# A change to a kernel

A Trainium2 kernel in raw Bass. Each change is traced through the code before it is run; then its result is given, and at the end why.

## The inputs

From the reference program:

~~~python
D_MODEL = 2048
BATCH = 1
SEQ = 256
DEPTH = 1
ALPHA = (2.0 * DEPTH) ** 0.25
BETA = (8.0 * DEPTH) ** -0.25
LN_EPS = 1e-5
RMS_EPS = 1e-5
SSD_D_INNER = 2 * D_MODEL
SSD_HEAD_DIM = 64
SSD_N_HEADS = SSD_D_INNER // SSD_HEAD_DIM
SSD_N_GROUPS = 8
SSD_HEADS_PER_GROUP = SSD_N_HEADS // SSD_N_GROUPS
SSD_D_STATE = 128
SSD_CONV_W = 4
SSD_CONV_DIM = SSD_D_INNER + 2 * SSD_N_GROUPS * SSD_D_STATE
SSD_CHUNK = 128
GLA_N_HEADS = 4
GLA_D_KEY = D_MODEL // 2
GLA_D_VALUE = D_MODEL
GLA_HEAD_K = GLA_D_KEY // GLA_N_HEADS
GLA_HEAD_V = GLA_D_VALUE // GLA_N_HEADS
GLA_GATE_RANK = 16
GLA_GATE_NORMALIZER = 16.0
GLA_CHUNK = 64
D_FF = 4 * D_MODEL
IN_SPLIT_SIZES = (SSD_D_INNER, SSD_CONV_DIM, SSD_N_HEADS, GLA_D_KEY, GLA_D_KEY, GLA_D_VALUE, GLA_D_VALUE, GLA_GATE_RANK, D_MODEL, D_MODEL)
D_IN_PROJ = SSD_D_INNER + SSD_CONV_DIM + SSD_N_HEADS + 2 * GLA_D_KEY + 2 * GLA_D_VALUE + GLA_GATE_RANK + 2 * D_MODEL
_first_inputs = first_inputs
DEPTH_2 = 2
GRID_W = 64
def setup_inputs(seed=0):
    out = dict(first_inputs(seed))
    for name, value in second_inputs(seed + 1).items():
        if name != "x":
            out[name + "_2"] = value
    return out
def setup_inputs(seed=0):
    import zlib
    import numpy as np
    out = dict(_drawn_inputs(seed))
    spreads = {}
    factors = {'norm_pre_2': 4.485,
     'norm_post_2': 6.879,
     'a_q_norm_2': 8.0,
     'a_k_norm_2': 8.0,
     'b_q_norm_2': 8.0,
     'b_kv_norm_2': 8.0,
     'c_rpb_2': 8.0}
    for name, (base, spread) in spreads.items():
        noise = np.random.default_rng([zlib.crc32(name.encode()), seed]).standard_normal(out[name].shape)
        drawn = base * np.exp(spread * noise) if base else spread * noise
        out[name] = __import__('jax').numpy.asarray(drawn.astype(out[name].dtype))
    for name, factor in factors.items():
        out[name] = (out[name] * factor).astype(out[name].dtype)
    return out
~~~

## The kernel

This version passes the check below. Parts that the changes do not touch are left out, as marked.

~~~python
from contextlib import ExitStack
import numpy as np
import concourse.bass as bass
import concourse.mybir as mybir
F32 = mybir.dt.float32
F32R = mybir.dt.float32r
ALU = mybir.AluOpType
ACT = mybir.ActivationFunctionType
AX = mybir.AxisListType.X
P = 128
S = 256
NT = S // P
D = 2048
KT = D // P
QK = 2
BLK = 512
NB = D // BLK
RAW_RING = 4
SPLIT_RING = 8
AHEAD = 4
DRAIN, STORE = 3, 5
# ... lines 22 to 28 stand in the diff
CONV_W = 4
CONV_T = 6
WARM, WARM_ON = 8, 14
# ... lines 32 to 45 left out
LAYERS = 2
HD = 128
A_H, A_KV, B_H, C_H = 8, 2, 4, 4
# ... lines 49 to 66 left out
C2_G = C2_V + C_H * HD
N_IN2 = C2_G + C_H * HD
# ... lines 69 to 72 left out
HB = SSD_HG // 2
DEC_PARTS = tuple((t, hb) for t in range(NT) for hb in range(2))
CONV_BANK = (4, 5, 6)
# ... lines 76 to 88 stand in the diff
    def __init__(self, nc, ctx, name, values, step=1):
        self.sem = ctx.enter_context(nc.semaphore(name))
        self.name, self.step, self.n = name, step, 0
        self.table = values.get(name)
# ... lines 93 to 98 left out
        key = key if isinstance(key, tuple) else (key,)
# ... lines 100 to 113 left out
        self.pieces = max(1, kts // QK)
        self.per = min(QK, kts)
        self.last = first + self.pieces - 1
        self.order, self.tiles = list(range(self.pieces)), None
        self.before, self.ends, self.flush = [], False, False
        self.halved, self.own, self.turns = {}, None, {}
# ... lines 120 to 128 left out
def in_turn(blocks):
# ... lines 130 to 133 left out
    last = None
    for b in blocks:
        for q in range(b.pieces):
# ... lines 137 to 139 left out
            last = name
# ... lines 141 to 146 left out
class Beside:
    def __init__(self, stages, sides):
        self.stages, self.coming, self.running = stages, list(sides), []
    def reach(self, p, every):
# ... lines 151 to 153 left out
        for one in list(self.running):
            while one[1] <= p:
                after = next(one[2], "over")
                if after == "over":
                    self.running.remove(one)
                    break
                one[1] = p + every if after is None else one[0] + after
    def finish(self):
        for one in self.running:
# ... lines 163 to 168 stand in the diff
    return ap.rearrange("p a b -> p (a b)")
def rows(ap):
# ... lines 171 to 173 left out
def tokens(t):
    return slice(t * P, (t + 1) * P)
# ... lines 176 to 181 left out
def schedule(i):
# ... lines 183 to 189 left out
    def edge_of(n, last):
        left = HALVED
        for b in reversed(last):
            b.own = n
            for q in range(b.pieces - 1, -1, -1):
                if left:
                    b.halved[q] = ("end", n)
# ... lines 197 to 208 stand in the diff
    w_dt, w_gk = weight_at(w_in, COL_DT, SSD_H), weight_at(w_in, COL_GK, GLA_R)
    into(COL_BC).before = [("start",)]
# ... lines 211 to 224 left out
    at = SSD_FIRST + SSD_G * SSD_PACE
# ... lines 226 to 232 left out
        b.tiles = upper
# ... lines 234 to 259 left out
    for l in range(LAYERS):
# ... lines 261 to 265 left out
        begin = b.first
# ... lines 267 to 300 left out
    sides.sort(key=lambda one: one[0])
    return blocks, sides
def emit(nc, ctx, values, i, out):
# ... lines 304 to 318 left out
    x_hi = sb("x_hi", [P, 2 * KT, S], F32R)
    x_lo = sb("x_lo", [P, 2 * KT, S], F32R)
    drained = sb("stage", [P, 2, NT, BLK])
    arena = sb("arena", [P, 14080])
    ident = sb("ident", [P, P])
    columns = sb("columns", [P, LAYERS, KT])
    bank = [ctx.enter_context(nc.psum_tensor(f"bank{b}", [P, BLK], F32)) for b in range(8)]
    class Room:
        def __init__(self, at=0):
# ... lines 328 to 360 left out
    load = [tally(f"load{n}", 16) for n in range(4)]
# ... lines 362 to 367 left out
    xr_in = [tally(f"xr{j}_in", 16) for j in range(NB)]
# ... lines 369 to 377 left out
    turned = stage("turned")
# ... lines 379 to 381 left out
    edge = stage("edge")
# ... lines 383 to 385 left out
    post = stage("post", "act dve")
# ... lines 387 to 435 left out
    dk, last = room(2, 2 * NT), room(2, 2 * NT)
# ... lines 437 to 447 left out
    total = room(NT, D)
    ln_g, ln_b = room(D), room(D)
    stats, mean_var = room(NT, 6 * NB), room(NT, 2)
# ... lines 451 to 463 left out
    xr, post_g, sq2, root = room(NT, D), room(D), room(NT, NB), room(2, 1)
    hts = [ht_early, room(HT_RING, BLK)]
# ... lines 466 to 505 left out
    ga, la, lu, nu = Grouped(), Latents(), LatentUnit(), Neighbour()
    def tensor():
        pe = nc.tensor
        def turn(b, source, n=4):
            for k in range(n):
                op = pe.transpose(bank[b][:, k * P:(k + 1) * P], source[:, k * P:(k + 1) * P], ident[:, :])
            return op
# ... lines 513 to 563 left out
        def ssd_group(g):
# ... lines 565 to 583 left out
            pe.transpose(bank[4][:, S:S + P], cv[:, 4, 0:P], ident[:, :]).then_inc(*ssd.pe("bt", g))
# ... lines 585 to 605 left out
            if g < SSD_UPPER:
                yield SSD_STEP["out"]
                pe.wait_ge(*ssd.dve["out", g])
                for t in range(NT):
                    turn(5 + t, xt[:, t, :]).then_inc(*ssd.pe("out", g, t))
# ... lines 611 to 618 stand in the diff
        def gla_head(h):
            yield GLA_STEP["gk"]
# ... lines 621 to 626 left out
            for t in range(NT):
                op = pe.matmul(bank[4][:, t * GLA_K:(t + 1) * GLA_K], lowt[0:GLA_R + 1, tokens(t)],
# ... lines 629 to 672 left out
        def turn_heads_o():
            for n in range(NB):
                for t in range(NT):
                    k = 2 * n + t
                    yield 3 + 3 * n + t
                    pe.wait_ge(*load[n]["heads_o", n])
                    pe.wait_ge(*(merge.dve["o_lo", k - 4] if k >= 4 else gla.dve["normed", GLA_H - 1, NT - 1]))
# ... lines 680 to 691 stand in the diff
                yield at
                for t in range(NT):
# ... lines 694 to 696 left out
                    turn(6 + t, x[:, t, :], tiles).then_inc(*unit.pe("latent", l, n, t))
        def turn_heads(key, source, banks, width, heads):
            for hh in range(heads):
                for t in range(NT):
                    op = pe.transpose(bank[banks[hh // 2]][0:width, (hh % 2) * S + t * P:(hh % 2) * S + (t + 1) * P],
                                      source(hh, t), ident[:, :])
            op.then_inc(*unit.pe(*key))
        def attend(key, at, parts, value, probs, pt, gate):
            yield at
            pe.wait_ge(*unit.act["kt", *key])
            for t in range(NT):
                for hh in range(UNIT_H):
                    o_ = bank[4 + 2 * t + hh // 2][:, (hh % 2) * S:(hh % 2 + 1) * S]
                    for n, (qf, kf) in enumerate(parts):
                        op = pe.matmul(o_, qf(hh)[:, tokens(t)], kf(hh), start=(n == 0), stop=(n == len(parts) - 1))
                op.then_inc(*unit.pe("scores", *key, t))
            def turn_probs(t):
                pe.wait_ge(*unit.act["exp", *key, t, 3])
                for hh in range(UNIT_H):
                    for kt in range(NT):
                        at = ((hh % 2) * NT + kt) * P
                        op = pe.transpose(bank[4 + hh // 2][:, at:at + P], probs[t][:, hh, kt * P:(kt + 1) * P],
                                          ident[:, :])
                op.then_inc(*unit.pe("turned_probs", *key, t))
            def times_values(t):
                pe.wait_ge(*unit.act["pt", *key, t])
                for hh in range(UNIT_H):
                    for kt in range(NT):
                        op = pe.matmul(bank[6 + t][:, hh * HD:(hh + 1) * HD], pt[:, hh, kt * P:(kt + 1) * P],
                                       value(hh, kt), start=(kt == 0), stop=(kt == NT - 1))
                op.then_inc(*unit.pe("values", *key, t))
            yield at + ATTEND["turn0"]
            turn_probs(0)
            yield at + ATTEND["values0"]
            pe.wait_ge(*unit.act["exp", *key, 1, 3])
            times_values(0)
            pe.wait_ge(*unit.act["pt", *key, 0])
            turn_probs(1)
            yield at + ATTEND["values1"]
            times_values(1)
            yield at + ATTEND["out"]
            for t in range(NT):
                pe.wait_ge(*unit.dve["gated", *key, t])
                turn(6 + t, gate[:, t, :]).then_inc(*unit.pe("turned_out", *key, t))
# ... lines 741 to 749 left out
        def latent_unit(l):
# ... lines 751 to 760 left out
            yield from attend(key, UNIT_STEP["scores"],
                              [(lambda h: lu.qt[:, h, :], lambda h: lu.kt[:, h, :]),
                               (lambda h: lu.qpe[:, h, :], lambda h: lu.kpe[:, 0, :])],
                              lambda h, kt: lu.kv[:, kt, h * 2 * HD + HD:(h + 1) * 2 * HD], lu.probs, lu.pt, lu.gate)
        def neighbour(l):
            key = (l, "c", 0)
            yield UNIT_STEP["turn2"]
# ... lines 768 to 774 stand in the diff
                  "edge": nothing, "skew": nothing, "latents": latents, "grouped": grouped,
                  "latent_unit": latent_unit, "neighbour": neighbour, "post_begins": nothing}
        def result(b):
            if b.kind == "gla_branch":
                j = b.info[0]
                for t in range(NT):
                    if j:
                        pe.wait_ge(*merge.dve["lo", j - 1, t])
                    pe.wait_ge(*merge.dve["merged", j, t])
                    turn(6 + t, merged[:, b.half, t, :]).then_inc(*merge.pe("turned", j, t))
            if b.kind == "hidden":
                f, j = b.info
                for t in range(NT):
                    if f or j:
                        pe.wait_ge(*hidden.dve["lo", *((f, j - 1) if j else (f - 1, NB - 1)), t])
                    pe.wait_ge(*drain_dve[b.number])
                    turn(6 + t, hid[:, b.half, t, :]).then_inc(*hidden.pe("turned", f, j, t))
        def factor_ready(b, q, ts):
            k = q * QK // 4
# ... lines 794 to 801 stand in the diff
                    pe.wait_ge(*merge.dve["lo", k, 1])
                if what[0] == "down":
                    pe.wait_ge(*hidden.dve["lo", what[1], k, 1])
# ... lines 805 to 808 left out
            if b.kind == "ssd_branch" and b.info[0] == 0:
                k = 2 * b.order[q]
                if k < KT and k % 4 == 0:
                    pe.wait_ge(*ssd.dve["lo", k // 4, NT - 1])
                if k >= KT and k % 4 == 0:
                    pe.wait_ge(*turned.dve["lo", 2 * (k - KT) // 4 + 1])
# ... lines 815 to 818 left out
        def stream():
            beside = Beside(stages, sides)
# ... lines 821 to 829 stand in the diff
                            pass
                    if b.number >= 2:
                        pe.wait_ge(*drained_by(blocks[b.number - 2]))
                if b.kind == "shared_in":
                    shared_columns(b, q)
                    beside.reach(p, b.every)
                    continue
                factor_ready(b, q, ts)
                if ts[0] == 0:
# ... lines 839 to 863 left out
    def scalar():
        act = nc.scalar
        A = act.activation
# ... lines 867 to 873 left out
        def high(b, x0, t, n=4):
            full = bank[b][:, 0:n * P].rearrange("p (k n) -> p k n", k=n)
            return A(x_hi[:, x0:x0 + n, tokens(t)], full, ACT.Copy)
# ... lines 877 to 917 left out
        def ssd_group(g):
# ... lines 919 to 959 left out
            for t, hb in DEC_PARTS:
                some = dec[:, t, hb * HB:(hb + 1) * HB, :]
# ... lines 962 to 979 left out
            for t in range(NT):
                act.wait_ge(*ssd.pe["x", g, t])
                A(xt[:, t, :], bank[5 + t][:, :], ACT.Copy).then_inc(*ssd.act("xt", g, t))
            yield SSD_STEP["y"]
            act.wait_ge(*ssd.pe["state", g])
            A(prev, bank[7][:, :], ACT.Copy).then_inc(*ssd.act("prev", g))
# ... lines 986 to 991 left out
            if g < SSD_UPPER:
                for t in range(NT):
                    act.wait_ge(*ssd.pe["out", g, t])
                    high(5 + t, KT + 4 * g, t).then_inc(*ssd.act("hi", g, t))
# ... lines 996 to 998 left out
        def turned_lower():
# ... lines 1000 to 1006 left out
            all_stored(start_of["dram", "proj", COL_GATE])
            gate_of(s_gate, s_grow, 0, 0)
# ... lines 1009 to 1016 stand in the diff
                    high(7, 4 * n, t).then_inc(*turned.act("hi", m))
                if n + 2 < 4:
                    act.wait_ge(*turned.pe["turned", 2 * n + 1])
                    fetch(n + 2)
        def gla_begin():
# ... lines 1022 to 1024 left out
            act.wait_ge(*turned.dve["ones"])
# ... lines 1026 to 1034 left out
        def gla_head(h):
# ... lines 1036 to 1043 left out
            A(flat(e2), flat(e2), ACT.Exp, scale=-1.0).then_inc(*gla.act("exp", h))
            act.wait_ge(*gla.dve["u", h])
            A(flat(gk), flat(e3), ACT.Ln).then_inc(*gla.act("ln", h))
# ... lines 1047 to 1081 left out
        def turn_heads_o():
# ... lines 1083 to 1088 left out
            begin = start_of["ssd_branch", NB - 1].first
            for n in range(NB):
                for t in range(NT):
# ... lines 1092 to 1094 left out
                    act.wait_ge(*summed[begin + 2 * n + 1])
                    high(4 + k % 4, 4 * n, t).then_inc(*merge.act("o_hi", k))
        def gate_of(gate, grow, j, which):
            at = COL_GATE + which * D + j * BLK
            act.dma_start(gate, proj[:, :, at:at + BLK]).then_inc(*mix_in[which](j))
            act.dma_start(grow, row_of(i["gate_bias"][0, which][j * BLK:(j + 1) * BLK], BLK)).then_inc(
                *mix_in[which](j))
        def sigmoid(gate, which, j):
            for t in range(NT):
                act.wait_ge(*merge.dve["gate", which, j, t])
                A(gate[:, t, :], gate[:, t, :], ACT.Sigmoid).then_inc(*merge.act("gate", which, j, t))
# ... lines 1106 to 1111 left out
        def sum_begins(n):
            if n == 0:
# ... lines 1114 to 1116 left out
                for c in range(NB):
                    yield
                    cols = slice(c * BLK, (c + 1) * BLK)
                    act.dma_start(total[:, :, cols], rows(i["x"][0])[:, :, cols]).then_inc(*total_in("total"))
                yield
# ... lines 1122 to 1130 stand in the diff
        def norm_weights(n):
            if n == 0:
# ... lines 1133 to 1139 stand in the diff
                yield
        def edge_stage(n):
            def squares(t, j):
                act.wait_ge(*edge.dve["sum", n, j, t])
                act.wait_ge(*post.act.now)
                A(junk[:, t * BLK:(t + 1) * BLK], total[:, t, j * BLK:(j + 1) * BLK], ACT.Square,
# ... lines 1146 to 1168 stand in the diff
            if n:
                act.wait_ge(*edge.act.now)
            A(spare, ident[:, 0:1], ACT.Sqrt).then_inc(*edge.act("ready", n))
# ... lines 1172 to 1217 left out
        def latents(l):
            act.dma_start(la.gq, row_of(i["b_q_norm_2"][l], B_QL)).then_inc(*load[0]("latents", l))
            act.dma_start(la.gkv, row_of(i["b_kv_norm_2"][l], B_KVL)).then_inc(*load[0]("latents", l))
            for n, at in ((1, 0), (0, 8)):
                x, _, w, tiles = la.parts[n]
# ... lines 1223 to 1244 left out
        def attend(key, at, probs, pt, scale, of_bias, gate, gate_col, x0):
            yield at
            def exponentials(t):
                act.wait_ge(*unit.dve["max", *key, t])
                for hh in range(UNIT_H):
                    src = (probs[t][:, hh, :] if of_bias
                           else bank[4 + 2 * t + hh // 2][:, (hh % 2) * S:(hh % 2 + 1) * S])
                    factor = 1.0 if of_bias else scale if scale else small[:, 4, t * UNIT_H + hh:t * UNIT_H + hh + 1]
                    A(probs[t][:, hh, :], src, ACT.Exp, bias=small[:, t, hh:hh + 1], scale=factor,
                      accum_out=small[:, 2 + t, hh:hh + 1]).then_inc(*unit.act("exp", *key, t, hh))
            def take_probs(t):
                act.wait_ge(*unit.pe["turned_probs", *key, t])
                for n in range(2):
                    A(pt[:, 2 * n:2 * n + 2, :], bank[4 + n][:, :].rearrange("p (h n) -> p h n", h=2),
                      ACT.Copy).then_inc(*unit.act("pt", *key, t))
            yield at + ATTEND["exp"]
            exponentials(0)
            exponentials(1)
            yield at + ATTEND["turn0"]
            fetch_gate(key, gate, gate_col)
            take_probs(0)
            yield at + ATTEND["values0"]
            act.wait_ge(*unit.pe["values", *key, 0])
            take_probs(1)
            act.wait_ge(*gate_in[key])
            for t in range(NT):
                A(gate[:, t, :], gate[:, t, :], ACT.Silu).then_inc(*unit.act("gate", *key, t))
            yield at + ATTEND["out"]
            for t in range(NT):
                act.wait_ge(*unit.pe["turned_out", *key, t])
                high(6 + t, x0, t).then_inc(*unit.act("out_hi", *key, t))
# ... lines 1276 to 1306 left out
        def latent_unit(l):
# ... lines 1308 to 1322 left out
            out_of_banks(("k", *key), lu.kt, (6, 7), HD)
            yield from attend(key, UNIT_STEP["scores"], lu.probs, lu.pt, QW ** -0.5, False, lu.gate, C2_BG, KT + A_H)
        def neighbour(l):
# ... lines 1326 to 1328 left out
            for to, at in ((nu.q, C2_Q), (nu.k, C2_K), (nu.v, C2_V)):
                all_stored(start_of["dram", "proj2", at, l])
                act.dma_start(to, proj2[:, :, at:at + UW]).then_inc(*load[0]("unit", *key))
# ... lines 1332 to 1338 stand in the diff
            yield
        stages = {"start": at_start, "shared": ssd_shared, "ssd": ssd_group, "lower": turned_lower,
# ... lines 1341 to 1343 left out
        def scaled(b):
            if b.kind == "latent_in" or b.info[0] == "proj2":
                act.wait_ge(*edge.act["root", 1 + b.info[-1], "hs"])
                return {"scale": hs[:, 0, :]}
            return {}
        def result(b):
            before = store_before(b)
            if b.kind == "shared_in":
                act.wait_ge(*summed[b.last])
                A(drained[0:b.n, b.half, 0, 0:S], bank[2 * b.half][0:b.n, 0:S], ACT.Copy).then_inc(
                    *drain_act(b.number))
            if b.kind == "dram":
                act.wait_ge(*summed[b.last])
                if before:
                    act.wait_ge(*sent_off(before))
                    if before.kind == "shared_in":
                        act.wait_ge(*shared.pe["dt"])
                A(drained[:, b.half, 0, 0:b.n], bank[2 * b.half][:, 0:b.n], ACT.Copy, **scaled(b)).then_inc(
                    *drain_act(b.number))
            if b.kind == "latent_in":
                n, l = b.info
                act.wait_ge(*summed[b.last])
# ... lines 1366 to 1431 left out
    def vector():
        dve = nc.vector
        TT, STT, TS = dve.tensor_tensor, dve.scalar_tensor_tensor, dve.tensor_scalar
# ... lines 1435 to 1439 left out
        def lower(b, x0, t, n=4):
            full = bank[b][:, 0:n * P].rearrange("p (k n) -> p k n", k=n)
            return TT(x_lo[:, x0:x0 + n, tokens(t)], full, x_hi[:, x0:x0 + n, tokens(t)].bitcast(F32), ALU.subtract)
# ... lines 1443 to 1476 left out
            dve.tensor_copy(flat(columns[:, :, :]), bank[6][:, P:P + LAYERS * KT]).then_inc(*shared.dve("columns"))
# ... lines 1478 to 1493 left out
        def ssd_group(g):
# ... lines 1495 to 1525 left out
            for t, hb in DEC_PARTS:
                some = dec[:, t, hb * HB:(hb + 1) * HB, :]
# ... lines 1528 to 1564 left out
            TT(xt[:, 1, :], xt[:, 1, :], yo, ALU.add).then_inc(*ssd.dve("both", g))
# ... lines 1566 to 1570 left out
            dve.wait_ge(*ssd.act["root", g])
            dve.wait_ge(*load[1]["ssd", g])
            for t in range(NT):
                op = STT(xt[:, t, :], xt[:, t, :], ysum[:, t, :], nw, ALU.mult, ALU.mult)
            op.then_inc(*ssd.dve("out", g))
            if g < SSD_UPPER:
                yield SSD_STEP["out"]
                for t in range(NT):
                    dve.wait_ge(*ssd.act["hi", g, t])
                    lower(5 + t, KT + 4 * g, t).then_inc(*ssd.dve("lo", g, t))
# ... lines 1581 to 1588 stand in the diff
            dve.wait_ge(*ssd.dve["out", SSD_G - 1])
            dve.wait_ge(*ssd.pe["off", SSD_G - 1])
            dve.wait_ge(*side_out["heads_y", SSD_G - 1])
            dve.memset(lowt[0:GLA_R + 1, :], 1.0).then_inc(*turned.dve("ones"))
            dve.memset(att, 0.0).then_inc(*gla.dve("zeros"))
            yield
        def gla_head(h):
# ... lines 1596 to 1605 left out
            STT(flat(e2), flat(e1), -1.0, flat(e1), ALU.mult, ALU.max).then_inc(*gla.dve("abs", h))
            dve.wait_ge(*gla.act["exp", h])
            TS(flat(e3), flat(e2), 1.0, None, ALU.add).then_inc(*gla.dve("u", h))
            dve.wait_ge(*gla.dve.now)
            STT(flat(e2), flat(e3), -1.0, flat(e2), ALU.add, ALU.subtract).then_inc(*gla.dve("rest", h))
# ... lines 1611 to 1615 left out
            TT(flat(gk), flat(gk), flat(e2), ALU.subtract).then_inc(*gla.dve("log", h))
            dve.wait_ge(*gla.dve.now)
            STT(flat(gk), x, 0.0, flat(gk), ALU.min, ALU.subtract).then_inc(*gla.dve("gk", h))
# ... lines 1619 to 1621 left out
            dve.tensor_copy(last, ends).then_inc(*gla.dve("last", h))
# ... lines 1623 to 1642 left out
            for half in range(2):
                part = part_of(half)
# ... lines 1645 to 1664 left out
        def turn_heads_o():
            for n in range(NB):
                for t in range(NT):
# ... lines 1668 to 1670 left out
                    lower(4 + k % 4, 4 * n, t).then_inc(*merge.dve("o_lo", k))
        def sigmoid(gate, grow, which, j):
            dve.wait_ge(*mix_in[which][j])
            for t in range(NT):
                TT(gate[:, t, :], gate[:, t, :], grow, ALU.add).then_inc(*merge.dve("gate", which, j, t))
        def edge_stage(n):
            ends = [b for b in blocks if b.own == n]
            def taken(b, t):
                j = b.info[1]
                dve.wait_ge(*(summed[b.last] if t else tail[b.number]))
                dve.wait_ge(*drain_dve.now)
                some = total[:, t, j * BLK:(j + 1) * BLK]
                TT(some, bank[2 * b.half + t][:, :], some, ALU.add).then_inc(*edge.dve("sum", n, j, t))
            def statistics(t):
                dve.wait_ge(*edge.dve["sum", n, NB - 1, t])
                dve.bn_stats(stats[:, t, 6 * (NB - 1):], total[:, t, (NB - 1) * BLK:]).then_inc(
                    *edge.dve("stats", n, t))
            def mean(t):
                if n < 2:
                    dve.wait_ge(*edge.dve["stats", n, t])
                    dve.bn_aggr(mean_var[:, t, :], stats[:, t, :]).then_inc(*edge.dve("mean_var", n, t))
                    dve.wait_ge(*edge.dve.now)
                    r = mean_var[:, t, 1:2]
                    root_of(edge, (n, t), r, r, 1, 1e-5)
                else:
                    dve.wait_ge(*post.act["square", n - 2, NB - 1, t])
                    dve.tensor_reduce(root[:, t, :], sq2[:, t, :], AX, ALU.add).then_inc(*edge.dve("squares", n, t))
                    dve.wait_ge(*edge.dve.now)
                    root_of(edge, (n, t), root[:, t, :], root[:, t, :], D, 1e-6)
            def gain(j, t):
# ... lines 1701 to 1729 stand in the diff
                mean(0)
                chunk(0)
                chunk(1)
# ... lines 1733 to 1798 left out
            if n == 2:
                gain(NB - 1, 1)
            chunk(7)
# ... lines 1802 to 1804 left out
            if n:
                yield 8
                for t in range(NT):
                    dve.wait_ge(*edge.act["square", n, t])
# ... lines 1809 to 1815 stand in the diff
        def latents(l):
            for n, at in ((1, 0), (0, 8)):
                x, g, w, tiles = la.parts[n]
# ... lines 1819 to 1824 left out
                for t in range(NT):
                    dve.wait_ge(*unit.act["root", l, "latent", n, t])
                    STT(x[:, t, :], x[:, t, :], la.sq[:, 2 * n + t, :], g, ALU.mult, ALU.mult).then_inc(
                        *unit.dve("latent", l, n, t))
                yield at + (4 if n else 2)
                for t in range(NT):
                    dve.wait_ge(*unit.act["latent_hi", l, n, t])
                    lower(6 + t, KT + 8 + 4 * n, t, tiles).then_inc(*unit.dve("latent_lo", l, n, t))
        def rope(x, heads, n, cos, sin, tmp, done):
            split = lambda a: a.rearrange("p h (b s e) -> p h b s e", b=2, s=2)
            xs, ts = split(x), split(tmp)
# ... lines 1836 to 1860 left out
        def attend(key, at, probs, scale, bias, gate, x0):
            yield at
            def maxima(t):
                top = small[:, t, 0:4]
                dve.wait_ge(*unit.pe["scores", *key, NT - 1 if bias is not None else t])
                for n in range(2):
                    sc = bank[4 + 2 * t + n][:, :].rearrange("p (h n) -> p h n", h=2)
                    if bias is not None:
                        pb = probs[t][:, 2 * n:2 * n + 2, :]
                        STT(pb, sc, scale, bias[:, t, 2 * n:2 * n + 2, :], ALU.mult, ALU.add).then_inc(
                            *unit.dve("biased", *key, t, n))
                        dve.wait_ge(*unit.dve.now)
                        sc = pb
                    op = dve.tensor_reduce(top[:, 2 * n:2 * n + 2], sc, AX, ALU.max)
                op.then_inc(*unit.dve("top", *key, t))
                dve.wait_ge(*unit.dve.now)
                if scale:
                    op = TS(top, top, -scale if bias is None else -1.0, None, ALU.mult)
                else:
                    op = STT(top, top, -1.0, small[:, 4, t * UNIT_H:(t + 1) * UNIT_H], ALU.mult, ALU.mult)
                op.then_inc(*unit.dve("max", *key, t))
            def one_over_sums(t):
                dve.wait_ge(*unit.act["exp", *key, t, 3])
                dve.reciprocal(small[:, 2 + t, 0:4], small[:, 2 + t, 0:4]).then_inc(*unit.dve("recips", *key, t))
            def gates(t):
                dve.wait_ge(*unit.act["gate", *key, t])
                dve.wait_ge(*unit.dve["recips", *key, t])
                g = gate[:, t, :].rearrange("p (h n) -> p h n", h=UNIT_H)
                TT(g, g, wide(small[:, 2 + t, 0:4].unsqueeze(2), [P, UNIT_H, HD]), ALU.mult).then_inc(
                    *unit.dve("gates", *key, t))
                dve.wait_ge(*unit.dve.now)
                dve.wait_ge(*unit.pe["values", *key, t])
                TT(gate[:, t, :], gate[:, t, :], bank[6 + t][:, :], ALU.mult).then_inc(*unit.dve("gated", *key, t))
            maxima(0)
            maxima(1)
            yield at + ATTEND["turn0"]
            one_over_sums(0)
            one_over_sums(1)
            yield at + ATTEND["values0"]
            gates(0)
            yield at + ATTEND["values1"]
            gates(1)
            yield at + ATTEND["out"]
            for t in range(NT):
                dve.wait_ge(*unit.act["out_hi", *key, t])
                lower(6 + t, x0, t).then_inc(*unit.dve("out_lo", *key, t))
        def grouped(l, u):
# ... lines 1908 to 1919 left out
            dve.wait_ge(*unit.act["root", *key, "k"])
            TT(ga.k, ga.k, wide(rk.unsqueeze(2), [P, NT, HD]), ALU.mult).then_inc(*unit.dve("scaled", *key, "k"))
            dve.wait_ge(*unit.dve.now)
            for t in range(NT):
                yield UNIT_STEP["norm"] + 1 + 2 * t
                one = lambda a: a[:, t, :].rearrange("p (h n) -> p h n", n=HD)
# ... lines 1926 to 1929 left out
            dve.wait_ge(*unit.act["root", *key, "q"])
            yield from attend(key, UNIT_STEP["scores"], ga.probs, None, None, ga.gate, KT + 4 * u)
        def latent_unit(l):
# ... lines 1933 to 1937 left out
            for t in range(NT):
# ... lines 1939 to 1943 left out
                rope(kr[:, t:t + 1, :], 1, B_ROPE, lu.cos[:, t, :], lu.sin[:, t, :], lu.tmp[:, 0:1, :],
                     ("k" if t else "k0", *key))
# ... lines 1946 to 1959 stand in the diff
            for t in ts:
                dve.wait_ge(*post.act["square", l, j, t])
                some = total[:, t, j * BLK:(j + 1) * BLK]
                TT(some, some, post_g[:, j * BLK:(j + 1) * BLK], ALU.mult).then_inc(*post.dve("gain", l, j, t))
        def nothing(*_):
            yield
        stages = {"start": at_start, "shared": ssd_shared, "ssd": ssd_group, "lower": turned_lower,
# ... lines 1967 to 1969 left out
        def out_of_bank(b, to, sums):
            if b.kind == "latent_in" or b.info[0] == "proj2":
                dve.wait_ge(*edge.act["root", 1 + b.info[-1], "hs"])
                return TS(to, sums, hs[:, 1, :], None, ALU.mult)
            return dve.tensor_copy(to, sums)
        def result(b):
            before = store_before(b)
            dve.wait_ge(*summed[b.last])
            if b.kind == "shared_in":
                return
            if b.kind == "dram":
                if before:
                    dve.wait_ge(*sent_off(before))
# ... lines 1983 to 2031 left out
            if b.kind == "sum":
                what, j, add = b.info
# ... lines 2034 to 2073 left out
    def gpsimd():
# ... lines 2075 to 2078 left out
        pool.wait_ge(*start.pe["turned", 7])
# ... lines 2080 to 2089 left out
        def biases(l):
# ... lines 2091 to 2093 left out
            pool.dma_start(nu.mask, rows(i["window"])).then_inc(*bias_in(l))
            for r in range(ROWS):
                half = slice((r % 2) * GRID, (r % 2 + 1) * GRID)
                for hh in range(C_H):
                    pool.dma_start(nu.bias[half, r // 2, hh * S:(hh + 1) * S].rearrange("p (a b) -> p a b", a=ROWS),
                                   bass.AP(skew.tensor, (hh * DR + ROWS - 1 - r) * GRID * P + GRID - 1,
                                           [[P - 1, GRID], [GRID * P, ROWS], [1, GRID]])).then_inc(*bias_in(l))
        def residual(l):
            pool.wait_ge(*unit.pe["turned_out", l, "c", 0, NT - 1])
# ... lines 2103 to 2109 stand in the diff
                    pool.dma_start(post_g[:, cols], row_of(i["norm_post_2"][l][cols], BLK)).then_inc(*post_in[j](l))
                else:
                    pool.dma_start(xr[:, :, cols], rows(out[0])[:, :, cols]).then_inc(*xr_in[j](l))
        sent = [b for b in blocks if b.kind == "dram"]
        sends([b for b in blocks if b.kind == "shared_in" or b.kind == "dram" and b.info[0] == "proj"])
        for l in range(LAYERS):
# ... lines 2116 to 2120 left out
    def sync():
        sp = nc.sync
        for p, (b, q) in enumerate(places):
            slot = p % RAW_RING
            if p < NB:
                sp.dma_start(xin[:, :, p * BLK:(p + 1) * BLK], rows(i["x"][0])[:, :, p * BLK:(p + 1) * BLK]).then_inc(
                    *load[p]("x", p))
            if p >= RAW_RING:
                sp.wait_ge(*split_lo[p - RAW_RING])
            col = 0
            for part in b.weight(b.order[q]):
                width = part.shape[-1]
                sp.dma_start(raw[:, slot, 0:b.per, col:col + width], part).then_inc(*landed[slot](p))
                col += width
# ... lines 2135 to 2141 stand in the diff
    tensor()
    scalar()
# ... lines 2144 to 2167 left out
    both = np.concatenate([w[0], b], axis=0)
# ... lines 2169 to 2171 left out
    both = np.concatenate([x, bc], axis=2)
    return np.ascontiguousarray(both.transpose(1, 3, 2, 0).reshape(SSD_G, P, CONV_T * (CONV_W + 1)))
def build(shapes, out_shape):
    def one(nc, values):
# ... lines 2176 to 2180 left out
def kernel(**inputs):
# ... lines 2182 to 2187 left out
    one = build(shapes, (1, S, D))
# ... lines 2189 to 2193 left out
~~~

## The check

Each version is built for the chip and then run in the instruction-level simulator with its race detector on. The run must end, and the outputs must be finite and agree with the reference within bounds. A version can fail by a data race, a semaphore race, a deadlock, NaN or inf, wrong values, a read of memory that it has not written, or a refusal by the build. The simulator fills memory that was never written with NaN and refuses most reads of bytes that still belong to an earlier tile.

## Change 1, to the kernel above

~~~diff
--- before.py
+++ after.py
@@ -22,7 +22,7 @@
 LEAD = 6
 SSD_FIRST, SSD_PACE = 54, 26
 GLA_PACE = 26
-LOWER_FIRST = 8
+LOWER_FIRST = 6
 SSD_IN = 2 * D
 SSD_G, SSD_HG, SSD_P, SSD_N = 8, 8, 64, 128
 SSD_H = SSD_G * SSD_HG
@@ -76,13 +76,15 @@
 SSD_UPPER = 4
 CHUNKS = ((0, 0), (1, 0), (0, 1), (1, 1), (2, 0), (3, 0), (2, 1), (3, 1))
 HALVED = 4
-RESIDUAL = ((-2, 0, True), (-1, 1, True), (0, 2, True), (1, 0, False), (2, 3, True), (3, 1, False), (4, 2, False),
-            (6, 3, False))
+RESIDUAL = (((-2, 0, True), (-1, 1, True), (0, 2, True), (1, 0, False), (2, 3, True), (3, 1, False), (4, 2, False),
+             (6, 3, False)),
+            ((-2, 0, True), (-2, 1, True), (-1, 2, True), (-1, 3, True), (0, 0, False), (1, 1, False), (2, 2, False),
+             (3, 3, False)))
 RESULT = (0, 1, 4, 5, 2, 3, 6, 7)
 HT_RING = 3
 SSD_STEP = {"load": 0, "u": 3, "dec": 6, "bt": 8, "z": 10, "x": 12, "y": 16, "off": 19, "out": 23}
 UNIT_FIRST, UNIT_PACE = 38, 22
-UNIT_STEP = {"norm": 3, "turn": 8, "turn2": 6, "scores": 10, "gate": 16}
+UNIT_STEP = {"norm": 3, "turn": 9, "turn2": 6, "scores": 11, "gate": 16}
 ATTEND = {"exp": 1, "turn0": 3, "values0": 5, "values1": 7, "out": 9}
 GLA_STEP = {"gk": 0, "qk": 3, "cs": 8, "att": 13, "o": 17, "out": 20}
 class Tally:
@@ -163,6 +165,12 @@
             for _ in one[2]:
                 pass
         self.running = []
+def parts_of(m):
+    return ((0, (0, 2)), (1, (2, 4))) if m == 0 else ((0, (0, 4)),)
+def bank_of(m, part):
+    return 7 if (m, part) == (0, 1) else 4 + m % 4
+def by_tile(ap):
+    return ap.rearrange("p (k n) -> p k n", n=P)
 def wide(ap, shape):
     return ap.to_broadcast(list(shape))
 def flat(ap):
@@ -197,12 +205,13 @@
                     left -= 1
         sides.append((b.last if b is last[-1] else last[-1].last, "edge", (n,)))
         if n < 3:
-            last[-1].turns[last[-1].pieces - 1, 1] = (n, 0)
+            last[-1].turns[last[-1].pieces - 1, 1] = [(n, 0, 0)]
     def edge_into(n, b):
         for q in range(2 * HALVED):
             b.halved[q] = ("begin", n, q // HALVED)
         for m, at in enumerate(((0, 0), (2, 0), (3, 0), (1, 1), (3, 1), (5, 0), (4, 1))):
-            b.turns[at] = (n, m + 1)
+            b.turns[at] = [(n, m + 1, 0)]
+        b.turns[0, 0].insert(0, (n, 0, 1))
     w_in = i["w_in"][0]
     def into(col, every=1):
         return block(weight_at(w_in, col, BLK), 0, KT, BLK, "dram", "proj", col, every=every)
@@ -611,8 +620,8 @@
         def turned_lower():
             for n in range(4):
                 for t in range(NT):
-                    yield LOWER_FIRST + 3 * n + t
                     m = 2 * n + t
+                    yield LOWER_FIRST + 2 * m
                     pe.wait_ge(*half_in[n % 2][n])
                     pe.wait_ge(*turned.dve["lo", m - 1] if m else ssd.act["prev", SSD_G - 1])
                     turn(7, halves[n % 2][:, t, :]).then_inc(*turned.pe("turned", m))
@@ -680,12 +689,17 @@
                     turn(4 + k % 4, total[:, t, n * BLK:(n + 1) * BLK]).then_inc(*merge.pe("o_turned", k))
         def nothing(*_):
             yield
-        def turn_chunk(n, m):
+        def turn_chunk(n, m, part):
             c, t = CHUNKS[m]
-            if m >= 4:
-                pe.wait_ge(*(edge.act["ht", n, m - 4] if n else edge.dve["lo", n, m - 4]))
-            pe.wait_ge(*edge.dve["y", n, m])
-            turn(4 + m % 4, total[:, t, c * BLK:(c + 1) * BLK]).then_inc(*edge.pe("turned", n, m))
+            k0, k1 = dict(parts_of(m))[part]
+            if m >= 3:
+                before = (m - 4, 0) if m >= 4 else (0, 1)
+                pe.wait_ge(*(edge.act[("ht", n, *before)] if n else edge.dve[("lo", n, *before)]))
+            pe.wait_ge(*edge.dve["y", n, m, part])
+            for k in range(k0, k1):
+                op = pe.transpose(bank[bank_of(m, part)][:, k * P:(k + 1) * P],
+                                  total[:, t, c * BLK + k * P:c * BLK + (k + 1) * P], ident[:, :])
+            op.then_inc(*edge.pe("turned", n, m, part))
         def latents(l):
             for n, at in ((1, 4), (0, 10)):
                 x, _, w, tiles = la.parts[n]
@@ -768,7 +782,7 @@
             pe.wait_ge(*load[0]["unit", *key])
             turn_heads(("q", *key), lambda h, t: nu.q[:, t, h * HD:(h + 1) * HD], (4, 5), HD, C_H)
             turn_heads(("k", *key), lambda h, t: nu.k[:, t, h * HD:(h + 1) * HD], (6, 7), HD, C_H)
-            yield from attend(key, UNIT_STEP["scores"], [(lambda h: nu.qt[:, h, :], lambda h: nu.kt[:, h, :])],
+            yield from attend(key, UNIT_STEP["scores"] - 1, [(lambda h: nu.qt[:, h, :], lambda h: nu.kt[:, h, :])],
                               lambda h, kt: nu.v[:, kt, h * HD:(h + 1) * HD], nu.probs, nu.pt, nu.gate)
         stages = {"start": at_start, "shared": ssd_shared, "ssd": ssd_group, "lower": turned_lower,
                   "gla_begin": nothing, "gla": gla_head, "heads_o": turn_heads_o, "sum_begins": nothing, "norm_weights": nothing,
@@ -794,8 +808,10 @@
             if b.number == 0 and q % 2 == 0:
                 pe.wait_ge(*start.dve["lo", q + 1])
             begins = b.halved.get(0, ("", 0, 0))
-            if begins[0] == "begin" and q % 2 == 0:
-                pe.wait_ge(*edge.dve["lo", begins[1], CHUNKS.index((k, ts[-1]))])
+            if begins[0] == "begin":
+                m, part = CHUNKS.index((k, ts[-1])), 0 if q % 2 == 0 else 1
+                if part in dict(parts_of(m)):
+                    pe.wait_ge(*edge.dve["lo", begins[1], m, part])
             if b.kind == "sum" and b.info[1] == 0 and q % 2 == 0:
                 what = b.info[0]
                 if what[0] == "mix":
@@ -821,9 +837,8 @@
             for b, q, ts in in_turn(blocks):
                 p = b.first + q
                 r = p % SPLIT_RING
-                turned_now = b.turns.get((q, ts[0] if len(ts) == 1 else None))
-                if turned_now:
-                    turn_chunk(*turned_now)
+                for one in b.turns.get((q, ts[0] if len(ts) == 1 else None), ()):
+                    turn_chunk(*one)
                 if q == 0 and ts[0] == 0:
                     for name, *info in b.before:
                         for _ in stages[name](*info):
@@ -1009,8 +1024,8 @@
             end = start_of["ssd_branch", 0].first
             for n in range(4):
                 for t in range(NT):
-                    yield LOWER_FIRST + 3 * n + t
                     m = 2 * n + t
+                    yield LOWER_FIRST + 2 * m
                     act.wait_ge(*turned.pe["turned", m])
                     if t == 0:
                         act.wait_ge(*summed[end - KT // QK + 2 * n + 1])
@@ -1122,9 +1137,9 @@
                 yield
                 act.wait_ge(*total_in["total"])
             else:
-                act.wait_ge(*edge.pe["turned", 0, 7])
-                act.wait_ge(*edge.dve["y", 0, 7])
-                act.wait_ge(*edge.dve["lo", 0, 7])
+                act.wait_ge(*edge.pe["turned", 0, 7, 0])
+                act.wait_ge(*edge.dve["y", 0, 7, 0])
+                act.wait_ge(*edge.dve["lo", 0, 7, 0])
             for t in range(NT):
                 yield
                 A(total[:, t, :], total[:, t, :], ACT.Copy, scale=ALPHA).then_inc(*total_up.act("scaled", n, t))
@@ -1133,7 +1148,7 @@
                 act.wait_ge(*merge.pe["o_turned", 7])
                 act.wait_ge(*drain_dve[start_of["ssd_branch", NB - 1].number])
             else:
-                act.wait_ge(*edge.dve["y", 0, 7])
+                act.wait_ge(*edge.dve["y", 0, 7, 0])
             for to, name in ((ln_g, ("ln1_g", "ln2_g")[n]), (ln_b, ("ln1_b", "ln2_b")[n])):
                 act.dma_start(to, row_of(i[name][0], D)).then_inc(*load[1]("ln", n))
                 yield
@@ -1146,23 +1161,25 @@
                   accum_out=sq2[:, t, j:j + 1]).then_inc(*post.act("square", n - 2, j, t))
             def take(m):
                 c, t = CHUNKS[m]
-                act.wait_ge(*edge.pe["turned", n, m])
-                if n == 0:
-                    high(4 + m % 4, 4 * c, t).then_inc(*edge.act("hi", n, m))
-                    return
-                ht = hts[n - 1][:, m % HT_RING, :]
-                if m >= HT_RING:
-                    act.wait_ge(*edge.dve["lo", n, m - HT_RING])
-                for k in range(4):
-                    part = slice(k * P, (k + 1) * P)
-                    op = A(ht[:, part], bank[4 + m % 4][:, part], ACT.Copy,
-                           scale=columns[:, n - 1, 4 * c + k:4 * c + k + 1])
-                op.then_inc(*edge.act("ht", n, m))
-                act.wait_ge(*edge.act.now)
-                A(x_hi[:, 4 * c:4 * c + 4, tokens(t)], ht.rearrange("p (k n) -> p k n", k=4), ACT.Copy).then_inc(
-                    *edge.act("hi", n, m))
+                for part, (k0, k1) in parts_of(m):
+                    act.wait_ge(*edge.pe["turned", n, m, part])
+                    cols = slice(k0 * P, k1 * P)
+                    hi = x_hi[:, 4 * c + k0:4 * c + k1, tokens(t)]
+                    if n == 0:
+                        A(hi, by_tile(bank[bank_of(m, part)][:, cols]), ACT.Copy).then_inc(*edge.act("hi", n, m, part))
+                        continue
+                    ht = hts[n - 1][:, m % HT_RING, :]
+                    if m >= HT_RING:
+                        act.wait_ge(*edge.dve["lo", n, m - HT_RING, 0])
+                    for k in range(k0, k1):
+                        one = slice(k * P, (k + 1) * P)
+                        op = A(ht[:, one], bank[bank_of(m, part)][:, one], ACT.Copy,
+                               scale=columns[:, n - 1, 4 * c + k:4 * c + k + 1])
+                    op.then_inc(*edge.act("ht", n, m, part))
+                    act.wait_ge(*edge.act.now)
+                    A(hi, by_tile(ht[:, cols]), ACT.Copy).then_inc(*edge.act("hi", n, m, part))
             def send(t, chunk):
-                act.wait_ge(*edge.dve["y", n, chunk])
+                act.wait_ge(*edge.dve["y", n, chunk, 0])
                 act.dma_start(rows(out[0])[:, t, :], total[:, t, :]).then_inc(*out_done(n - 1, t))
             def one_over_root(t):
                 root_of(edge, (n, t), mean_var[:, t, 1:2] if n < 2 else root[:, t, :])
@@ -1332,7 +1349,7 @@
             yield UNIT_STEP["turn2"]
             out_of_banks(("q", *key), nu.qt, (4, 5), HD)
             out_of_banks(("k", *key), nu.kt, (6, 7), HD)
-            yield from attend(key, UNIT_STEP["scores"], nu.probs, nu.pt, HD ** -0.5, True, nu.gate, C2_G,
+            yield from attend(key, UNIT_STEP["scores"] - 1, nu.probs, nu.pt, HD ** -0.5, True, nu.gate, C2_G,
                               KT + A_H + B_H)
         def post_begins(l):
             all_stored(start_of["sum", ("rest", l), 0, True])
@@ -1581,8 +1598,8 @@
         def turned_lower():
             for n in range(4):
                 for t in range(NT):
-                    yield LOWER_FIRST + 3 * n + t
                     m = 2 * n + t
+                    yield LOWER_FIRST + 2 * m
                     dve.wait_ge(*turned.act["hi", m])
                     lower(7, 4 * n, t).then_inc(*turned.dve("lo", m))
         def gla_begin():
@@ -1701,29 +1718,29 @@
                 times_gain(n - 2, j, (t,))
             def chunk(m):
                 c, t = CHUNKS[m]
-                cols = slice(c * BLK, (c + 1) * BLK)
-                some = total[:, t, cols]
                 dve.wait_ge(*edge.act["root", n, t])
-                if n < 2:
-                    dve.wait_ge(*load[1]["ln", n])
-                    STT(some, some, mean_var[:, t, 0:1], ln_g[:, cols], ALU.subtract, ALU.mult).then_inc(
-                        *edge.dve("centred", n, m))
-                    dve.wait_ge(*edge.dve.now)
-                    op = STT(some, some, mean_var[:, t, 1:2], ln_b[:, cols], ALU.mult, ALU.add)
-                else:
-                    dve.wait_ge(*post.dve["gain", n - 2, c, t])
-                    dve.wait_ge(*xr_in[c][n - 2])
-                    op = STT(some, some, root[:, t, :], xr[:, t, cols], ALU.mult, ALU.add)
-                op.then_inc(*edge.dve("y", n, m))
+                for part, (k0, k1) in parts_of(m):
+                    cols = slice(c * BLK + k0 * P, c * BLK + k1 * P)
+                    some = total[:, t, cols]
+                    if n < 2:
+                        dve.wait_ge(*load[1]["ln", n])
+                        STT(some, some, mean_var[:, t, 0:1], ln_g[:, cols], ALU.subtract, ALU.mult).then_inc(
+                            *edge.dve("centred", n, m, part))
+                        dve.wait_ge(*edge.dve.now)
+                        op = STT(some, some, mean_var[:, t, 1:2], ln_b[:, cols], ALU.mult, ALU.add)
+                    else:
+                        dve.wait_ge(*post.dve["gain", n - 2, c, t])
+                        dve.wait_ge(*xr_in[c][n - 2])
+                        op = STT(some, some, root[:, t, :], xr[:, t, cols], ALU.mult, ALU.add)
+                    op.then_inc(*edge.dve("y", n, m, part))
             def low(m):
                 c, t = CHUNKS[m]
-                dve.wait_ge(*edge.act["hi", n, m])
-                if n == 0:
-                    lower(4 + m % 4, 4 * c, t).then_inc(*edge.dve("lo", n, m))
-                    return
-                part = x_lo[:, 4 * c:4 * c + 4, tokens(t)]
-                TT(part, hts[n - 1][:, m % HT_RING, :].rearrange("p (k n) -> p k n", k=4),
-                   x_hi[:, 4 * c:4 * c + 4, tokens(t)].bitcast(F32), ALU.subtract).then_inc(*edge.dve("lo", n, m))
+                for part, (k0, k1) in parts_of(m):
+                    dve.wait_ge(*edge.act["hi", n, m, part])
+                    tiles = slice(4 * c + k0, 4 * c + k1)
+                    source = hts[n - 1][:, m % HT_RING, :] if n else bank[bank_of(m, part)][:, :]
+                    TT(x_lo[:, tiles, tokens(t)], by_tile(source[:, k0 * P:k1 * P]),
+                       x_hi[:, tiles, tokens(t)].bitcast(F32), ALU.subtract).then_inc(*edge.dve("lo", n, m, part))
             def into_layer():
                 taken(ends[0], 0)
                 statistics(0)
@@ -1809,7 +1826,7 @@
                 both = flat(hs)
                 root_of(edge, (n, "hs"), both, both, D, 1e-6)
         def make_skew(l):
-            dve.wait_ge(*edge.pe["turned", 1 + l, 7])
+            dve.wait_ge(*edge.pe["turned", 1 + l, 7, 0])
             dve.wait_ge(*edge.dve.now)
             dve.memset(la.edge, 0.0).then_inc(*edge.dve("zeros", l))
             yield
@@ -1946,14 +1963,14 @@
             yield from attend(key, UNIT_STEP["scores"], lu.probs, QW ** -0.5, None, lu.gate, KT + A_H)
         def neighbour(l):
             key = (l, "c", 0)
-            yield UNIT_STEP["scores"] - 1
+            yield UNIT_STEP["scores"] - 2
             dve.wait_ge(*bias_in[key[0]])
             for t in range(NT):
                 bt = nu.bias[:, t, :].rearrange("p (h n) -> p h n", h=C_H)
                 TT(bt, bt, wide(nu.mask[:, t, :].unsqueeze(1), [P, C_H, S]), ALU.add).then_inc(
                     *unit.dve("mask", *key, t))
             dve.wait_ge(*unit.dve.now)
-            yield from attend(key, UNIT_STEP["scores"], nu.probs, HD ** -0.5,
+            yield from attend(key, UNIT_STEP["scores"] - 1, nu.probs, HD ** -0.5,
                               nu.bias.rearrange("p t (h n) -> p t h n", h=C_H), nu.gate, KT + A_H + B_H)
         def times_gain(l, j, ts=tuple(range(NT))):
             dve.wait_ge(*post_in[j][l])
@@ -2103,7 +2120,7 @@
             pool.wait_ge(*unit.dve["out_lo", l, "c", 0, NT - 1])
             pool.wait_ge(*out_done[l, NT - 1])
             first = start_of["sum", ("rest", l), 0, True].first
-            for at, j, weights in RESIDUAL:
+            for at, j, weights in RESIDUAL[l]:
                 pool.wait_ge(*summed[first + at])
                 cols = slice(j * BLK, (j + 1) * BLK)
                 if weights:
@@ -2135,7 +2152,7 @@
         for m in RESULT:
             c, t = CHUNKS[m]
             cols = slice(c * BLK, (c + 1) * BLK)
-            sp.wait_ge(*edge.dve["y", 1 + LAYERS, m])
+            sp.wait_ge(*edge.dve["y", 1 + LAYERS, m, parts_of(m)[-1][0]])
             sp.dma_start(rows(out[0])[:, t, cols], total[:, t, cols]).then_inc(*result_out(m))
         sp.wait_ge(*result_out.now)
     sync()
~~~

### Trace

1. Hunks in order.
- `LOWER_FIRST` 8→6, and the lower turns step `2 * m` on PE, ACT and DVE (bank 7, `turned`).
- `RESIDUAL` is per layer (`post_g`, `xr`).
- `UNIT_STEP` turn 8→9, scores 10→11; `neighbour` subtracts one.
- New helpers `parts_of`, `bank_of`, `by_tile`.
- `turns` holds lists; `(n, 0, 1)` goes before piece 0 of the next block.
- `turn_chunk`, `factor_ready`, `take`, `chunk` and `low` gain a part: banks 4-7, `x_hi`, `x_lo`, `hts`, semaphore `edge`.
- Keys for `edge` y, turned and lo gain a part in `sum_begins`, `norm_weights`, `send`, `make_skew` and `sync`.

2. Shapes. For m=0, part 0 has k 0..1 (columns 0:256) and part 1 has k 2..3 (256:512). Other m have one part, k 0..3. In `take`, `by_tile` of 256 columns gives [P,2,128], and `hi` is `x_hi[:, 4c+k0:4c+k1, tokens(t)]`, also [P,2,128]. In `low` all three operands agree, with at most one from PSUM. Transposes write 128 fp32 columns inside one 2 KiB bank. In `chunk`, `ln_g[:, cols]`, `ln_b[:, cols]` and `xr[:, t, cols]` follow the same columns as `some`. The operands are legal.

3. Banks. `bank_of(0,0)`=4, `bank_of(0,1)`=7, m=1→5, 2→6, 3→7, 4→4, 7→7. Does m=3 overwrite part 1 in bank 7? `before = (0, 1)` for m=3, so PE waits `lo` of (0,1) for n=0 and `ht` of (0,1) otherwise. For n=0 both readers are covered, since `low` itself waits for `hi`. For n>0 only ACT reads the bank. m=4 waits on (0,0), m=7 on (3,0). Every reuse has its wait.

4. Is bank 7 free when (n,0,1) first writes it, earlier than m=3 used to? For n=0 the previous reader is `lower` of the merged blocks; `pe.wait_ge(*merge.dve["lo", k, 1])` runs for k=0..3 in the first sum block, before the last piece. For n=1 the same holds with `hidden.dve["lo", what[1], k, 1]`. For n=2 the previous reader is `out_lo` of the neighbour unit at t=1. PE's wait is among the left-out lines of `factor_ready`, but the rest sum consumes those `x_lo` tiles before the edge. No printed line puts a later reader on bank 7.

5. PE order around an edge. The last block's final piece at t=1 issues (n,0,0) first. The next block at (0,0) issues (n,0,1), then (n,1,0), from `insert(0, ...)`. Then (2,0)→m=2, (3,0)→m=3, (1,1)→m=4, (3,1)→m=5, (5,0)→m=6, (4,1)→m=7. Each single-element list unpacks properly, and an absent key gives `()`.

6. `factor_ready`: piece q has k=q//2. At q=0,t=0 it waits lo(n,0,0); at q=1,t=0 lo(n,0,1). q=3,t=0 has k=1, m=1, part 1, which is not in the dict, so no wait; q=2 took lo(n,1,0). q=4,t=0 gives m=4, turned at (1,1), earlier. q=6,t=1 gives m=7, turned at (4,1), earlier. No factor is read before its wait.

7. Can `take(0)` or `low(0)` now deadlock? Both wait for (n,0,1), behind the last piece's t=1 matmuls. PE needs for that the splits up to the last piece and y(n,0,1). `chunk(0)` issues both y parts in one go, before `chunk(1)` and before any `low(0)`. The splits needed run `AHEAD` pieces early; those of the last piece already had to precede the tail that `taken(ends[0], 0)` waits on. The turn also stands before the `drained_by` wait of the new block, so it needs nothing from DVE's later drains. m=1 needs y(n,1,0), and `chunk(1)` directly follows `chunk(0)`. The left-out part of `into_layer` is not guessed at; the printed order gives no cycle.

8. The `hts` ring. m=3 reuses slot 0, and ACT waits only `lo` of (0,0): `edge.dve["lo", n, m - HT_RING, 0]`. DVE's lo(n,0,1) still reads slot 0 columns 256:512. Is that a race? ACT first waits `turned(n,3,0)`. PE issues that turn at (3,0), after its own wait on lo(n,0,1) at piece 1,t=0. The chain DVE lo(0,1) → PE wait → transpose m=3 → ACT closes it. Slots 1 and 2 are read by one instruction each, covered by lo(m-3,0).

9. WAR on `x_hi` and `x_lo`. Part 1 writes tiles 2..3 for tokens 0. Their t=0 matmuls precede both turns on PE, and the Trainium skill's TensorE page states that matmuls start and complete in program order. The remaining t=1 matmuls use tokens 1. The order holds.

10. Same-engine hazards: `centred` to y has `edge.dve.now` per part; `ht` to `hi` has `edge.act.now`. Part 1 of `chunk(0)` touches disjoint columns. Consumers of whole rows: `send` waits on the last chunk's y, whose count on the same counter comes after (0,1). `sync` takes `parts_of(m)[-1][0]`, which is 1 for m=0, so both halves are complete. `make_skew` and `sum_begins` wait on m=7, behind everything.

11. Lower turns: due at 6,8,...,20 instead of 8,9,11,12,14,15,17,18, the same on all three engines. PE's wait on lo m-1 stays, as does ACT's `summed[end - KT // QK + 2 * n + 1]`. With side start s, turn 1 sits at s+8 and depends on summed[end-7], so end ≤ s+15 is needed (formerly 16). Turn 7 at s+20 must precede the wait on lo 7 at end+14. The lines giving s are left out. The printed window, s+6 < end ≤ s+15, is wide, and a start about one block (8 pieces) before end lies inside it. It stays open but unlikely to fail. Bank 7's first writer still waits on `ssd.act["prev", SSD_G - 1]`.

12. Units: scores 11 plus out 9 is 20, below pace 22, so units do not newly overlap. `neighbour` keeps 10 on PE, ACT and DVE, and its mask adds stay at 9. Waits are unchanged.

13. `RESIDUAL[1]`: all four column groups appear once True and once False. Loads come earlier, yet the stage still first waits on `turned_out`, `out_lo` and `out_done[l, NT - 1]`, so unit buffers and `out` are settled. Consumers wait on `post_in[j][l]` and `xr_in[c][n - 2]`. Layer 0's reads of `xr` and `post_g` lie behind its edge, long before. Whether `xr` shares arena bytes with something used until a later sum piece is in left-out `room` lines; what is printed reads as pacing.

14. Weighing. No printed line gives a certain fault. Open points are the lower stage's start against `end` and the arena under `xr`. The riskiest new access is DVE's lo(n,0,1) read of `hts` slot 0 against ACT's m=3 write, closed by PE's wait `edge.dve["lo", begins[1], m, part]` before `turned(n,3,0)`. The new bank 7 use is closed by `before = (0, 1)`. The forecast is a pass, with deadlock the likeliest alternative.

Verdict before the run: it passes the check (chance of passing: 82 in 100).

### Result

The version passed the check. It also gave the right result on a Trainium2 chip.

## Why change 1 passed

A near version failed with a data race:

~~~text
PsumBankConflict: PSUM bank conflict (core 0): PE WRITE(bank4) and the earlier Activation READ(bank4) both use PSUM bank 4, partitions 0-31, and nothing orders them: the earlier instruction is Activation instruction #1111 and engine PE is only synchronized with Activation instructions through #1110.
Prior Instruction I-19324 : ACT Activation wait:S[edge_pe]>=1 out=[dt.float32r@x_hi_set:[[8192, 128], [256, 2], [1, 128]]] in=[dt.float32@bank4_set:[[512, 128], [1, 256]], 0, 1, 0] func=ActivationFunctionType.Copy  update:S[edge_act]++1
[cut]
~~~

From that version to this one:

~~~diff
--- before.py
+++ after.py
@@ -168,4 +168,6 @@
 def parts_of(m):
     return ((0, (0, 2)), (1, (2, 4))) if m == 0 else ((0, (0, 4)),)
+def bank_of(m, part):
+    return 7 if (m, part) == (0, 1) else 4 + m % 4
 def by_tile(ap):
     return ap.rearrange("p (k n) -> p k n", n=P)
@@ -691,10 +693,10 @@
             c, t = CHUNKS[m]
             k0, k1 = dict(parts_of(m))[part]
-            if m >= 4:
-                last = parts_of(m - 4)[-1][0]
-                pe.wait_ge(*(edge.act["ht", n, m - 4, last] if n else edge.dve["lo", n, m - 4, last]))
+            if m >= 3:
+                before = (m - 4, 0) if m >= 4 else (0, 1)
+                pe.wait_ge(*(edge.act[("ht", n, *before)] if n else edge.dve[("lo", n, *before)]))
             pe.wait_ge(*edge.dve["y", n, m, part])
             for k in range(k0, k1):
-                op = pe.transpose(bank[4 + m % 4][:, k * P:(k + 1) * P],
+                op = pe.transpose(bank[bank_of(m, part)][:, k * P:(k + 1) * P],
                                   total[:, t, c * BLK + k * P:c * BLK + (k + 1) * P], ident[:, :])
             op.then_inc(*edge.pe("turned", n, m, part))
@@ -1165,5 +1167,5 @@
                     hi = x_hi[:, 4 * c + k0:4 * c + k1, tokens(t)]
                     if n == 0:
-                        A(hi, by_tile(bank[4 + m % 4][:, cols]), ACT.Copy).then_inc(*edge.act("hi", n, m, part))
+                        A(hi, by_tile(bank[bank_of(m, part)][:, cols]), ACT.Copy).then_inc(*edge.act("hi", n, m, part))
                         continue
                     ht = hts[n - 1][:, m % HT_RING, :]
@@ -1172,5 +1174,5 @@
                     for k in range(k0, k1):
                         one = slice(k * P, (k + 1) * P)
-                        op = A(ht[:, one], bank[4 + m % 4][:, one], ACT.Copy,
+                        op = A(ht[:, one], bank[bank_of(m, part)][:, one], ACT.Copy,
                                scale=columns[:, n - 1, 4 * c + k:4 * c + k + 1])
                     op.then_inc(*edge.act("ht", n, m, part))
@@ -1737,5 +1739,5 @@
                     dve.wait_ge(*edge.act["hi", n, m, part])
                     tiles = slice(4 * c + k0, 4 * c + k1)
-                    source = hts[n - 1][:, m % HT_RING, :] if n else bank[4 + m % 4][:, :]
+                    source = hts[n - 1][:, m % HT_RING, :] if n else bank[bank_of(m, part)][:, :]
                     TT(x_lo[:, tiles, tokens(t)], by_tile(source[:, k0 * P:k1 * P]),
                        x_hi[:, tiles, tokens(t)].bitcast(F32), ALU.subtract).then_inc(*edge.dve("lo", n, m, part))
~~~

`turn_chunk` now turns chunk 0 in two parts, so PE writes part 1 while ACT may still read part 0. What keeps this right is `return 7 if (m, part) == (0, 1) else 4 + m % 4`, applied at the transpose, both ACT reads and the DVE read.

The near version used `bank[4 + m % 4]` for both parts. Its message shows ACT waiting `S[edge_pe]>=1` and reading the first 256 columns of bank 4 into `x_hi`: part 0 of chunk 0 at edge 0. The PE write is likely part 1's transpose. It had waited only on `edge.dve["y", n, m, part]`, which says nothing of ACT's read, hence PE synchronised only through #1110. Other columns do not help: the PSUM page of the Trainium skill makes bank × quadrant the unit of collision, and the message blames the same unit.

Moving part 1 creates a new reuse, m=3 in bank 7. `before = (m - 4, 0) if m >= 4 else (0, 1)` closes it: PE waits on `lo` at edge 0, on `ht` at later edges, where ACT is the only reader of the bank.

The trace in hindsight. The forecast was right. Step 3 decided it, with the two-bank split and the m=3 wait. It did not spell out that part 1 in bank 4 would race with ACT's read of part 0.

Step 8: "Slots 1 and 2 are read by one instruction each" is false. Each use has two readers, ACT's `A(hi, by_tile(ht[:, cols]), ...)` and DVE's subtraction; `low` waits for `hi`, so the wait on `lo` covers both.

Resting on left-out lines: step 4's last reader of bank 7 before edge 2, step 7's rest of `into_layer`, step 10's chunk passed to `send`, step 11's stage start and `end+14` (which assumes an unpermuted `order`), and step 13's arena layout. The pass settles these doubts for this schedule.

To carry over. When one PSUM chunk is split so that TensorE writes the second part while another engine may read the first, check the bank of each part, not its columns. Where a part moves to another bank, check that bank's next writer for a wait on the moved part's last reader.
